# A change to a kernel

A Trainium2 kernel in Tile. Each change is traced through the code before it is run; then its result is given, and at the end why.

## The inputs

From the reference program:

~~~python
D_MODEL = 1024
BATCH = 1
SEQ = 512
DEPTH = 1
CHUNK = 64
Q_BLOCK = 128
SB_HEADS = 8
SB_HEAD_DIM = 64
SB_WIDTH = SB_HEADS * SB_HEAD_DIM
HG_HEADS = 4
HG_HEAD_DIM = 128
HG_WIDTH = HG_HEADS * HG_HEAD_DIM
N_BRANCH = 2
D_FF = 4 * D_MODEL
IN_COLS = 3 * SB_WIDTH + 4 * HG_WIDTH + N_BRANCH * D_MODEL
EPS = 1e-6
DEPTH_2 = 2
GRID_W = 64
CTX_LEN = 256
N_MIXERS = 2
N_A = (DEPTH_2 + 1) // 2
N_B = DEPTH_2 // 2
MLA_HEADS = 8
QK_NOPE = 128
QK_ROPE = 64
V_DIM = 128
QK_DIM = QK_NOPE + QK_ROPE
Q_LORA = 384
KV_LORA = 256
ROPE_THETA = 10000.0
GM_CHUNK = 128
GM_GROUPS = 8
GM_HALF = 2 * D_MODEL
GM_GROUP_DIM = GM_HALF // GM_GROUPS
FFN_HIDDEN = 4 * D_MODEL
N_MOD = 6
_drawn_inputs = setup_inputs
def setup_inputs(seed=0):
    out = dict(first_inputs(seed))
    for name, value in second_inputs(seed + 1).items():
        if name != "x":
            out[name + "_2"] = value
    return out
def setup_inputs(seed=0):
    import zlib
    import numpy as np
    out = dict(_drawn_inputs(seed))
    spreads = {}
    factors = {'b_gate': 6.064,
     'lb_logits': 2.766,
     'hg_norm_g': 3.349,
     'ctx_2': 4.913,
     'norm_mix_g_2': 3.259,
     'mla_q_a_norm_2': 8.0,
     'mla_kv_a_norm_2': 8.0,
     'mla_q_norm_2': 8.0,
     'mla_k_norm_2': 8.0,
     'gm_ln_g_2': 5.454,
     'gm_ln_b_2': 24.207,
     'gm_bs_2': 5.698,
     'norm_ffn_g_2': 4.561}
    for name, (base, spread) in spreads.items():
        noise = np.random.default_rng([zlib.crc32(name.encode()), seed]).standard_normal(out[name].shape)
        drawn = base * np.exp(spread * noise) if base else spread * noise
        out[name] = __import__('jax').numpy.asarray(drawn.astype(out[name].dtype))
    for name, factor in factors.items():
        out[name] = (out[name] * factor).astype(out[name].dtype)
    return out
~~~

## The kernel

This version passes the check below. Parts that the changes do not touch are left out, as marked.

~~~python
from contextlib import ExitStack, contextmanager
import numpy as np
import concourse.bass as bass
import concourse.tile as tile
from concourse import mybir
F32 = mybir.dt.float32
F32R = mybir.dt.float32r
BF16 = mybir.dt.bfloat16
U8 = mybir.dt.uint8
U32 = mybir.dt.uint32
I32 = mybir.dt.int32
AF = mybir.ActivationFunctionType
ALU = mybir.AluOpType
AX = mybir.AxisListType
PSUM = bass.MemoryType.PSUM
T = 512
TC = 256
EPS = 1e-6
ORDER = """
H0f0 S0f1 S0f2 S0f0 S0a S0z0 S0t0 S0z1 S0z2 S0t1 S0t2 S0z3 S0z4 S0t3 S0v0 H0f1 H0f2 S0t4 H0f3 S1f2 H0a H0c S1f1
S0z5 S0z6 H0b H0d H0e H0l7 H0l4 H0l1 S1f0 H0l5 H0l2 S0t5 S0t6 H0l0 H0l6 H0l3 S0z7 H0o H0p H0r S0t7 S0v1 S1a S1z0
S1t0 S1z1 S1t1 S1z2 S1t2 S1z3 S1t3 S1z4 S1z5 S1v0 S1t4 S1t5 H2f2 S1z6 S1z7 S2f0 S1t6 S2f1 S1t7 S2f2 S1v1 S2a
S2z0 S2t0 S3f1 S2z1 H1f1 S2z2 S2z3 S2t1 S2t2 S2t3 H1f0 S2z4 S2z5 S2v0 S2t4 S2t5 S2z6 S3f0 S2z7 H3f3 S2t6 H1f2
S2t7 H1f3 H1a H1c S2v1 H1b H1d H1e H1l7 S3f2 S3a H1l3 H2f3 S3z0 H1l2 S3t0 S3z1 H1l4 H1l6 S3z2 H3f0 H1l0 S3t1
S3t2 S3z3 S3t3 S3z4 S3v0 H1l5 S3z5 S3t4 H1l1 S3t5 S3z6 S3t6 H2f1 H1o H1p B4 S3z7 S3t7 H2f0 H2a H1r H2c H2b H2d
H2e H2l7 H2l4 S3v1 H3f2 A0 B5 H2l6 G0 H2l1 A1 H3f1 G1 H2l5 H3a H2l0 H2l3 H2l2 H3c H3b H3d H3e H3l3 H3l2 H3l7 A2
H3l1 H3l0 G2 H3l4 A3 H3l6 G3 H3l5 H3o A6 H2o A4 H2p G4 H3p H2r A5 G5 G6 B0 H3r M0 B7 A7 G7 B1 B3 M1 B2 M2 M3 M4
B6 M5 M6 M7
"""
TAGS = dict(sb=6, hg=16, gate=7)
LATER = (15, 32, 14, 26, 7, 26, 8, 29, 8, 40, 10, 31, 14, 40, 5, 29)
ADA = ((2, 2, 3, 4, 5, 6, 8, 8, 9, 9, 10, 11, 12, 13, 14, 15, 18, 19, 20, 21, 22, 23, 25, 26, 27, 28, 29, 30, 31, 32, 33, 34, 36, 37, 38, 39, 40, 41, 42, 43, 44, 45, 46, 47, 48, 50, 51, 51), (4, 5, 6, 7, 8, 9, 10, 11, 12, 13, 14, 15, 16, 17, 18, 19, 20, 21, 22, 23, 24, 25, 26, 27, 28, 29, 30, 31, 32, 33, 34, 35, 36, 37, 38, 39, 40, 41, 42, 43, 44, 45, 46, 47, 48, 49, 50, 51))
WARM = 9
FAST = (False, True)
MIXED = ("m0 m1 m2 p0 m3 p1 m4 p2 m5 p3 m6 m7", "m0 m1 p0 m2 p1 m3 m4 p2 m5 p3 m6 m7")
HALF = (slice(0, TC), slice(TC, T))
LEVELS = (64, 32, 16, 8, 4, 2, 1)
COLS = (
    ("g1", 8), ("bg", 16), ("lba", 4), ("lbb", 4), ("hgg", 4), ("g2", 8), ("gf", 8),
    ("ab0", 48), ("ab1", 48), ("nm0", 8), ("nm1", 8), ("nf0", 8), ("nf1", 8),
    ("qan", 3), ("kvan", 2), ("qnn", 1), ("qnp", 1), ("knn", 1), ("knp", 1), ("lng", 16), ("lnb", 16),
)
COL = {}
_at = 0
for _n, _w in COLS:
    COL[_n] = _at
    _at += _w
NCOL = _at
def cut(rs, c):
    return [(h[:, c], l[:, c]) for h, l in rs]
BANKS = dict(k="P", K="PO", q="P", Q="P", v="PO", t="O", a="O", w="P")
BEGIN = "a0 a1 z0 k0 k1 a2 k2 z2 q0 q1 z1 q2 n0 q3 v0 n1 Q2 Q0 K0 v1 K2 v2"
UNITS = ("s0 t0 s1 m0 v0* t1 v1* m1 v2* v3* p0 t2 v4* v5* K1* Q1* p1 o0 o1 o2 p2 o3",
# ... lines 54 to 56 left out
MAN = ""
TAIL = "t0 t1 t2 p0 p1 p2 w3"
ENG = dict(scale="P", kr="DP", kp="DP", pt="D", v="D", k="D", cos="P")
CTX = (20, 22, 25, 26, 27, 28, 30)
class Kernel:
    def __init__(self, ctx, tc, aps, tap=None):
        self.ctx, self.tc, self.nc, self.a = ctx, tc, tc.nc, aps
        self.tap = tap or (lambda *x: None)
    def S(self, n=T, dt=F32, name="t"):
        return self.sp.tile([128, n], dt, tag="s", name=name)
    def H(self, name="t"):
        return self.hp.tile([128, TC], F32, tag="h", name=name)
    def F(self, n=T, dt=F32, name="f", tag="f"):
        return self.fp.tile([128, n], dt, tag=tag, name=name, bufs=self.tags.get(tag))
    def P(self, name="ps"):
        return self.pp.tile([128, 512], F32, tag="ps", name=name)
    def O(self, name="po"):
        return self.pp.tile([128, 512], F32, tag="po", name=name)
    def Q(self, name="pq", tag="pq"):
        return self.pq.tile([128, 512], F32, tag=tag, name=name, bufs=self.banks[tag])
    @contextmanager
    def phase(self, name, banks, **tags):
        tc = self.tc
        with tc.tile_pool(name=f"f{name}", bufs=1, reuse_waits="tile") as self.fp, ExitStack() as es:
            self.tags, self.banks = tags, banks
            self.pq = es.enter_context(tc.tile_pool(name=f"q{name}", bufs=1, space=PSUM, reuse_waits="tile"))
            yield
    def col(self, name, i=0):
        c = COL[name] + i
        return self.cols[:, c:c + 1]
    def tt(self, out, a, b, op, eng=None):
        (eng or self.nc.vector).tensor_tensor(out=out, in0=a, in1=b, op=op)
    def stt(self, out, a, s, b, op0, op1, eng=None):
        (eng or self.nc.vector).scalar_tensor_tensor(out=out, in0=a, scalar=s, in1=b, op0=op0, op1=op1)
    def act(self, out, x, func, scale=1.0, bias=0.0, **k):
        self.nc.scalar.activation(out=out, in_=x, func=func, scale=scale, bias=bias, **k)
    def split_into(self, hi, lo, x, gain=None, eng=None):
        nc = self.nc
        if gain is None:
            nc.scalar.copy(hi, x)
            self.tt(lo, x, hi.bitcast(F32), ALU.subtract, eng)
        else:
            self.act(hi, x, AF.Copy, scale=gain)
            self.stt(lo, x, gain, hi.bitcast(F32), ALU.mult, ALU.subtract)
    def split(self, x, gain=None, n=T, tag=None, eng=None):
        if tag is None:
            hi, lo = self.S(n, F32R, "hi"), self.S(n, F32R, "lo")
        else:
            hi, lo = self.F(n, F32R, "hi", tag), self.F(n, F32R, "lo", tag)
        self.split_into(hi, lo, x, gain, eng)
        return hi, lo
    def wraw(self, src):
        n = src.shape[-1]
        raw = self.wp.tile([128, 1024], F32, tag="wr", name="wr")[:, :n]
        self.last_load = self.nc.sync.dma_start(raw, src)
        return raw
    def wload(self, src):
        n = src.shape[-1]
        raw = self.wraw(src)
        hi = self.wp.tile([128, 1024], F32R, tag="wh", name="wh")[:, :n]
        lo = self.wp.tile([128, 1024], F32R, tag="wl", name="wl")[:, :n]
        self.split_into(hi, lo, raw)
        return hi, lo
    def wkeep(self, src):
        raw, out = self.wraw(src), []
        for i in range(2):
            w = self.split(raw[:, 512 * i:512 * i + 512], tag="f")
            out += self.wsplit(w, 4)
        return out
    def wsplit(self, w, k, c=128):
        hi, lo = w
        return [(hi[:, i * c:(i + 1) * c], lo[:, i * c:(i + 1) * c]) for i in range(k)]
    def mm3(self, out, ls, rs, start=True, stop=True, **k):
        n = len(ls)
        for i, ((lh, ll), (rh, rl)) in enumerate(zip(ls, rs)):
            for j, (l, r) in enumerate(((lh, rh), (lh, rl), (ll, rh))):
                self.nc.tensor.matmul(out, l, r, start=start and i == j == 0, stop=stop and i == n - 1 and j == 2, **k)
                self.tick(out.shape[-1])
    def region(self):
        self.due, self.open = [], self.tc.manual_schedule(engines={mybir.EngineType.PE})
        self.open.__enter__()
    def region_end(self):
        while self.due:
            self.due.pop(0)[1]()
        self.open.__exit__(None, None, None)
        self.due = self.open = None
    def later(self, n, f):
        self.due.append([n, f])
    def tick(self, n):
        if self.due:
            for d in self.due:
                d[0] -= n / 256
            for d in [d for d in self.due if d[0] <= 0]:
                self.due.remove(d)
                d[1]()
    def soon(self):
        return self.tc.high_priority(offset=400)
    def mm(self, out, l, r, start=True, stop=True):
        self.nc.tensor.matmul(out, l, r, start=start, stop=stop)
    def recip(self, out, x):
        self.nc.vector.reciprocal(out=out, in_=x)
    class Sum:
        def __init__(self, k, n=T, gains=None):
            self.k, self.n, self.gains, self.acc = k, n, gains, []
# ... lines 161 to 174 left out
        def half(self, x, z, m):
            k, g = self.k, self.gains
            sq = k.H("sq")
            k.act(sq, x[:, HALF[z]], AF.Square)
            a = [y[:, HALF[z]] for y in self.acc]
            k.tt(a[0], a[0], sq, ALU.add)
            if g is not None:
                k.stt(a[1], sq, g[:, m, 1:2], a[1], ALU.mult, ALU.add)
        def collect(self, out, z):
            k, n = self.k, len(self.acc)
            for i, x in enumerate(self.acc):
                for t in range(2):
                    c = slice(TC * z + 128 * t, TC * z + 128 * t + 128)
                    r = k.ones[:, 0:2] if n == 1 else k.sel[:, 2 * i:2 * i + 2]
                    k.mm(out[:, 2 * t:2 * t + 2], x[:, c], r, i == t == 0, i == n - 1 and t == 1)
    def small(self, n=8, dt=F32, name="c"):
        return self.cp.tile([128, 16], dt, tag="c", name=name)[:, :n]
    def sums(self, acc, n=T, bank=None):
        ps = (bank or self.P)()
        for t in range(n // 128):
            self.mm(ps[:, 2 * t:2 * t + 2], acc[:, 128 * t:128 * t + 128], self.ones[:, 0:2])
        return ps[:, :n // 64]
    def rsqrt(self, out, x, d):
        v = self.nc.vector
        a = self.small(16, name="ra")[:, :x.shape[1]]
        v.tensor_scalar(out=a, in0=x, scalar1=1.0 / d, scalar2=EPS, op0=ALU.mult, op1=ALU.add)
        self.newton(out, a)
    def newton(self, out, a):
        b = self.small(16, name="rb")[:, :a.shape[1]]
        self.nc.vector.tensor_scalar(out=out.bitcast(I32), in0=a.bitcast(I32), scalar1=-0.5, scalar2=1597463007.0,
                                     op0=ALU.mult, op1=ALU.add)
        for _ in range(3):
            self.tt(b, out, out, ALU.mult)
            self.stt(b, b, -0.5, a, ALU.mult, ALU.mult)
            self.stt(out, b, 1.5, out, ALU.add, ALU.mult)
    def spread(self, c, n=T, bank=None, i=0):
        k = n // 128
        d = self.S(n, name="diag")
        self.tt(d.rearrange("p (k c) -> p k c", c=128), self.ident[:, None, :].to_broadcast([128, k, 128]),
                c.rearrange("p (k two) -> p k two", two=2)[:, :, i:i + 1].to_broadcast([128, k, 128]), ALU.mult)
        ps = (bank or self.P)()
        self.mm(ps[:, :n], self.ones, d)
        return ps[:, :n]
    def rstd(self, acc, d, n=T, bank=None):
        c = self.small()[:, :n // 64]
        self.rsqrt(c, self.sums(acc, n, bank), d)
        return self.spread(c, n, bank)
    def mod_gain(self, norm, m, which):
        o = self.kp.tile([128, 8], F32, tag=f"mg{self.uid}", name="mg")
        self.uid += 1
        sc = m[:, 8 * which:8 * which + 8]
        c = COL[norm]
        self.stt(o, sc, 1.0, self.cols[:, c:c + 8], ALU.add, ALU.mult)
        return o
    def first(self, ps, ws, xs):
        for c in HALF:
            todo = [(i, x, p, w) for i, x in enumerate(cut(xs, c)) for p, w in zip(ps, ws)]
            for i, x, p, w in sorted(todo, key=lambda t: ps.index(t[2])) if c is HALF[1] else todo:
                self.mm3(p[:, c], w[i:i + 1], [x], i == 0, i == len(xs) - 1)
        self.region_end()
    def down(self, srcs, rs, bank, residual, sums, done, whole=4, begun={}):
        for m in range(whole):
            ps = begun[m][0] if m in begun else bank()
            for i, src in enumerate(srcs[m] if m not in begun else ()):
                self.mm3(ps, self.wsplit(self.wload(src), 8), rs[8 * i:8 * i + 8], i == 0, i == len(srcs[m]) - 1)
            x = residual(m, ps, slice(0, T))
            sums.add(x, m)
        todo = [(m, i) for m in range(whole, 8) for i in range(len(srcs[m]))]
        when, self.edge = LATER[4 * self.edge:4 * self.edge + 4], self.edge + 1
        kept = {}
        self.region()
        for z, c in enumerate(HALF):
            cols = self.O()
            for m in range(whole, 8)[::1 - 2 * z]:
                ps = bank()[:, :TC]
                order = list(enumerate(srcs[m]))[::1 - 2 * z]
                for i, src in order:
                    if z == 0:
                        kept[m, i] = self.wkeep(src) if (m, i) != todo[-1] else self.wsplit(self.wload(src), 8)
                    self.mm3(ps, kept[m, i], cut(rs[8 * i:8 * i + 8], c), i == order[0][0], i == order[-1][0])
                last = m == (7 if z == 0 else whole)
                with self.soon():
                    x = residual(m, ps, c)
                    sums.half(x, z, m)
                if not last:
                    continue
                def norm(z=z, cols=cols, when=when):
                    with self.soon():
                        sums.collect(cols, z)
                        then = done(z, cols)
                        def spread():
                            with self.soon():
                                r = self.spread(then[0], TC, self.P, then[2])
                            then[1](r)
                        self.later(when[2 * z + 1], spread)
                self.later(when[2 * z], norm)
    def renorm(self, norm, m, which):
        state = []
        def done(z, cols):
            if not state:
                self.xs = [(self.S(T, F32R, "hl"), self.S(T, F32R, "hl")) for _ in range(8)]
                state.append(self.mod_gain(norm, m, which + 1))
            c = self.small()[:, :4]
            self.rsqrt(c, cols[:, :4], 1024)
            return (c, lambda r: self.modulate(self.xs, self.x, r, state[0], m[:, 8 * which:8 * which + 8], HALF[z]), 0)
        return done
    def modulate(self, out, xs, r, gains, shifts, c):
        for k in range(8):
            t = self.H("mod")
            self.stt(t, xs[k][:, c], gains[:, k:k + 1], r, ALU.mult, ALU.mult)
            hi, lo = (x[:, c] for x in out[k])
            if k % 2:
                self.act(t, t, AF.Identity, bias=shifts[:, k:k + 1])
                self.nc.scalar.copy(hi, t)
                self.tt(lo, t, hi.bitcast(F32), ALU.subtract, self.nc.gpsimd)
            else:
                self.act(hi, t, AF.Identity, bias=shifts[:, k:k + 1])
                self.stt(lo, t, shifts[:, k:k + 1], hi.bitcast(F32), ALU.add, ALU.subtract)
    def context(self):
        nc, a, mc = self.nc, self.a, self.m[2]
        cx, sc = [], self.Sum(self, TC)
        for k in range(8):
            x = self.F(TC, name="cx", tag="cx")
            nc.sync.dma_start(x, a["ctxT"][k])
            sc.add(x)
            cx.append(x)
        yield
        r = self.rstd(sc.acc[0], 1024, TC)
        xc = [(self.F(TC, F32R, "hl", "xc"), self.F(TC, F32R, "hl", "xc")) for _ in range(8)]
        self.modulate(xc, cx, r, self.mod_gain("nm0", mc, 1), mc[:, 0:8], slice(0, TC))
        yield
        hi, lo, pe = self.S(T, F32R, "ckv"), self.S(T, F32R, "ckv"), self.S(name="pe")
        raw, ss = [], self.Sum(self, TC)
        for i in range(2):
            ps = self.P()[:, :TC]
            self.mm3(ps, self.wsplit(self.wload(a["wkv_a"][i]), 8), xc)
            ss.add(ps)
            t = self.H("ckv")
            self.act(t, ps, AF.Copy, scale=self.col("kvan", i))
            raw.append(t)
            yield
        ps = self.P()[:, :TC]
        self.mm3(ps, self.wsplit(self.wload(a["wkv_a"][2]), 8), xc)
        self.act(pe[:, TC:], ps, AF.Square)
        self.act(pe[:, :TC], ps, AF.Copy, scale=self.col("knp"))
        yield
        r = self.rstd(ss.acc[0], 256, TC)
        c = []
        for i in range(2):
            self.tt(raw[i], raw[i], r, ALU.mult)
            self.split_into(hi[:, HALF[i]], lo[:, HALF[i]], raw[i])
            c.append((hi[:, HALF[i]], lo[:, HALF[i]]))
        self.ctx_kv = c, pe[:, :TC], pe[:, TC:]
    def ada_begin(self):
        nc, a = self.nc, self.a
        self.sc = []
        for i in range(2):
            t = self.F(1024, F32, "silu", "silu")
            nc.sync.dma_start(t, a["cc"][i:i + 1, :].to_broadcast([128, 1024]))
            for j in range(2):
                v = t[:, j * 512:(j + 1) * 512]
                s = self.S(name="sg")
                self.act(s, v, AF.Sigmoid)
                self.tt(v, v, s, ALU.mult)
            self.sc.append(t)
    def ada(self, layer, lo, hi):
        nc = self.nc
        for n in range(lo, hi):
            w = self.wp.tile([128, 1024], F32, tag="wr", name="ada")
            nc.sync.dma_start(w, self.a["ada"][layer, n])
            outs = [(self.m[layer], self.sc[0])]
            if layer == 0 and n < 16:
                outs.append((self.m[2], self.sc[1]))
            for m, s in outs:
                d = self.F(1024, BF16, "adaj", "adaj")
                nc.vector.scalar_tensor_tensor(out=d, in0=w, scalar=1.0, in1=s, op0=ALU.mult, op1=ALU.mult,
                                               accum_out=m[:, n:n + 1])
        c = COL[f"ab{layer}"]
        for m in ([self.m[0]] if layer == 0 else [self.m[1]]):
            self.tt(m[:, lo:hi], m[:, lo:hi], self.cols[:, c + lo:c + hi], ALU.add)
        if layer == 0 and lo < 16:
            h = min(hi, 16)
            self.tt(self.m[2][:, lo:h], self.m[2][:, lo:h], self.cols[:, c + lo:c + h], ALU.add)
    def block_sums(self, xs, eng=None):
        B = [[] for _ in range(7)]
        a0, a1 = HALF
        add, sub = ALU.add, ALU.subtract
        def step(k):
            x, y = (self.S(name="bx") for _ in range(2))
            for z, (h, l) in ((x, xs[k]), (y, xs[k + 4])):
                self.tt(z, h.bitcast(F32), l.bitcast(F32), add, eng)
            out = [(self.F(TC, F32R, "bh", "cb"), self.F(TC, F32R, "bl", "cb")) for _ in range(3)]
            out.append(tuple(z[:, a1] for z in xs[k]))
            t, u = (self.S(name="bt") for _ in range(2))
# ... lines 369 to 378 left out
    def seven(self, w, w_next, B, eng):
# ... lines 380 to 386 left out
        def pair(*parts):
            h, l = (self.wp.tile([128, 1024], F32R, tag=t, name=t) for t in ("wh", "wl"))
            for i, p in enumerate(parts):
                c = slice(512 * i, 512 * i + 512)
                self.split_into(h[:, c], l[:, c], p)
            return [self.wsplit((h[:, 512 * i:512 * i + 512], l[:, 512 * i:512 * i + 512]), 4) for i in range(len(parts))]
        self.tt(s3, a11, a21, sub, eng)
        self.tt(s1, a21, a22, add, eng)
# ... lines 395 to 402 left out
        u = [self.S(name="u") for _ in range(2)]
        k = dict(skip_group_check=True)
        self.mm3(x[:, a0], w11, B[0], True, True)
        nc.scalar.copy(p, x[:, a0])
        self.mm3(y[:, a1], w3, B[6], True, False)
        self.mm3(y[:, a0], w1, B[4], False, True)
        nc.scalar.copy(s, y)
        self.mm3(x[:, a1], w2, B[5], False, True, **k)
# ... lines 411 to 419 left out
        return u
    def mlp(self, w1, w2, xs, residual, scale=None, extra=None, down=None, halves=True, fast=None):
        step = [0]
        def tick():
            if extra:
                extra(step[0])
                step[0] += 1
# ... lines 427 to 450 left out
        def ff2(g, acts, tiles=range(8)):
            if g == 3 and down:
                self.down([[w2[g * 8 + m]] for m in range(8)], acts, self.Q, residual, *down)
                return
            for m in tiles:
                w = self.wload(w2[g * 8 + m])
                ps = self.Q()
                self.mm3(ps, self.wsplit(w, 8), acts)
                x = residual(m, ps, slice(0, T))
                if g == 3:
                    self.nc.sync.dma_start(self.a["out"][m], x)
                tick()
        def ff1_fast(g, j, r):
            u = self.seven(w1[g * 8 + j], w1[g * 8 + j + 4], B, fast)
            for i in (1, 0):
                self.stt(u[i], u[i], 0.0, u[i], ALU.max, ALU.mult)
                r[j + 4 * i] = self.split(u[i], tag="f")
                tick()
        if fast:
            B, sums = self.block_sums(xs)
            late = []
            acts = ff1(0, lambda j: late.append(sums(j - 3)) if 3 <= j < 7 else None)
            for f in late:
                f()
            for g in range(3):
                nx = [None] * 8
                for what in (MIXED[0] if g == 0 else MIXED[1]).split():
                    i = int(what[1])
                    if what[0] == "p":
# ... lines 480 to 490 left out
    def run(self):
        nc, tc, ctx, a = self.nc, self.tc, self.ctx, self.a
        self.uid, self.edge, self.due = 0, 0, None
        self.kp = kp = ctx.enter_context(tc.tile_pool(name="const", bufs=1))
        self.wp = ctx.enter_context(tc.tile_pool(name="w", bufs=3))
        self.sp = ctx.enter_context(tc.tile_pool(name="s", bufs=30))
        self.cp = ctx.enter_context(tc.tile_pool(name="c", bufs=12))
        self.dp = ctx.enter_context(tc.tile_pool(name="d", bufs=1, space=bass.MemoryType.DRAM))
        self.pp = ctx.enter_context(tc.tile_pool(name="ps", bufs=2, space=PSUM))
        self.cols = kp.tile([128, NCOL], F32, tag="cols", name="cols")
        self.ones = kp.tile([128, 128], F32, tag="ones", name="ones")
        nc.vector.memset(self.ones, 1.0)
        self.eps = kp.tile([128, 1], F32, tag="eps", name="eps")
        nc.vector.memset(self.eps, EPS)
        self.ident = kp.tile([128, 128], F32, tag="ident", name="ident")
        self.sel = kp.tile([128, 8], F32, tag="sel", name="sel")
        self.m = m0, m1, mc = [kp.tile([128, 48], F32, tag=f"m{i}", name="m") for i in range(3)]
        with self.phase("a", dict(wT=3, o=1), xs=16, qv=8, hm=2, rs=1, lb=1, **TAGS):
            self.mixer_one()
        self.hp = ctx.enter_context(tc.tile_pool(name="h", bufs=6))
        with self.phase("b", dict(pq=4), f=32, relu=2, silu=2, adaj=1, cx=8, xc=16):
            self.mlp_one()
        with self.phase("c", dict(pl=2, pc=1, o=1), cs=2, pe0=1, kd=1, ckv0=4, v=13, qpe=4, qn=5, k=16, pt=4,
                        pr=4, sm=6, rq=2):
            self.mla(m0, mc)
        with self.phase("d", dict(pq=4), f=34, relu=3, silu=2, adaj=1):
            self.mla_out(m0)
            self.tap("x2", self.x)
            self.modulated_mlp(0, m0)
        self.tap("x3", self.x)
        with self.phase("e", dict(pq=4), f=44, big=3, st=4, mv=4, rv=4, b=2):
            self.gmlp(m1)
        self.tap("x4", self.x)
        with self.phase("f", dict(pq=4), f=32, relu=4, cb=24):
            self.modulated_mlp(1, m1)
    def mlp_one(self):
        nc, a, h = self.nc, self.a, self.x
        xs = [self.split(h[m], self.col("g2", m)) for m in range(8)]
        self.tap("h", h)
        ssq, r2 = self.ss, []
        def scale():
            if not r2:
                r = self.S(name="rstd")
                nc.scalar.copy(r, self.rstd(ssq.acc[0], 1024))
                r2.append(r)
            return r2[0]
        self.ada_begin()
        g2 = self.kp.tile([128, 16], F32, tag="g2", name="g2").rearrange("p (k two) -> p k two", two=2)
        nc.vector.memset(g2[:, :, 0:1], 1.0)
        gf = self.cols[:, COL["gf"]:COL["gf"] + 8].unsqueeze(2)
        self.tt(g2[:, :, 1:2], gf, gf, ALU.mult)
        m0 = self.m[0]
        def residual(m, ps, c):
            self.tt(h[m][:, c], h[m][:, c], ps, ALU.add)
            return h[m]
        ctx = self.context()
        def extra(i):
            for n in range(48):
                if ADA[0][n] == i:
                    self.ada(0, n, n + 1)
            if i in CTX:
                next(ctx, None)
        self.c1 = self.kp.tile([128, 8], F32, tag="c1", name="c1")
        gs = self.kp.tile([128, 8], F32, tag="gh", name="gh")
        def done(z, cols):
            if z == 0:
                self.xs = [(self.S(T, F32R, "hl"), self.S(T, F32R, "hl")) for _ in range(8)]
                self.tt(gs, self.mod_gain("nm0", m0, 1), self.cols[:, COL["gf"]:COL["gf"] + 8], ALU.mult)
            a, e, v = self.small(4), self.small(4), self.nc.vector
            v.tensor_scalar(out=a, in0=cols[:, :4], scalar1=1.0 / 1024, scalar2=None, op0=ALU.mult)
            a1, a2 = (a.rearrange("p (t two) -> p t two", two=2)[:, :, i:i + 1] for i in range(2))
            v.tensor_scalar(out=a1, in0=a1, scalar1=EPS, scalar2=None, op0=ALU.add)
            self.stt(a2, a1, EPS, a2, ALU.mult, ALU.add)
            self.newton(e, a)
            v.tensor_copy(out=self.c1[:, 4 * z:4 * z + 4], in_=e)
            return e, lambda r: self.modulate(self.xs, h, r, gs, m0[:, 0:8], HALF[z]), 1
        self.h = h
        self.mlp(a["ff1"], a["ff2"], xs, residual, scale, extra,
                 (self.Sum(self, gains=g2), done), False)
        self.tap("h2", h)
    def mixer_one(self):
# ... lines 572 to 574 left out
        for m in (0, 4, 8):
            parts[m] = [self.wp.tile([128, 1024], d, tag=t, name=t) for t, d in (("wr", F32), ("wh", F32R), ("wl", F32R))]
            ws[m] = parts[m][1:]
        x = [self.S(name="x") for _ in range(8)]
        with tc.manual_schedule(engines={mybir.EngineType.SP}):
            nc.sync.dma_start(self.cols, a["cols"])
            for k in range(8):
                c = slice(128 * k, 128 * k + 256)
                nc.sync.dma_start(x[k], a["xT"][k])
                for m, (raw, _, _) in parts.items() if k % 2 == 0 else ():
                    nc.sync.dma_start(raw[:, c], a["w_in"][m][:, c])
            nc.sync.dma_start(self.ident, a["ident"])
        ps = self.O()
        for _ in range(WARM):
# ... lines 589 to 601 left out
        def norm():
            if not state:
                state["r"] = self.S(name="rstd")
                nc.scalar.copy(state["r"], self.rstd(ssq.acc[0], 1024, bank=self.O))
            return state["r"]
        def feat(m, name="u", tag="f"):
            ps = pre.pop(m, None)
            if ps is None:
                w = self.wload(a["w_in"][m])
                ps = self.P()
                self.mm3(ps, self.wsplit(w, 8), xs)
            t = self.F(name=name, tag=tag)
            self.tt(t, ps, norm(), ALU.mult)
            return t
# ... lines 616 to 628 left out
        def gate(b, m):
            t = gates[b, m] = feat(28 + 8 * b + m, "gate", "gate")
            self.act(t, t, AF.Sigmoid, bias=self.col("bg", 8 * b + m))
# ... lines 632 to 697 left out
        def turn(h, i):
            if i == 0:
                bank = [self.Q("wT", "wT") for _ in range(3)]
                s["wT"] = [bank[0], bank[1], bank[2], bank[1][:, 384:]]
            b = s["b", h, i]
            for j in range(i + 1):
                nc.tensor.transpose(s["wT"][j][:, 128 * (i - j):128 * (i - j) + 128], b[:, 128 * j:128 * j + 128],
                                    self.ident)
# ... lines 706 to 721 left out
        def qkv(i):
            s[i] = feat(4 * i + p, "qkv", "sb")
# ... lines 724 to 747 left out
        ca, cb = (self.cols[:, COL[n]:COL[n] + 4] for n in ("lba", "lbb"))
# ... lines 749 to 758 left out
    def hgrn(self, h, do, feat, out):
        nc, lb, oml, masks, reset, s = self.nc, self.lb, self.oml, self.masks, self.reset, {}
        C3 = lambda x: x.rearrange("p (c t) -> p c t", t=128)
        def fiqg(i):
            s[i] = feat(12 + 4 * i + h, "fiqg", "hg")
# ... lines 764 to 795 left out
        def edges():
            q, k, b = s[2], s["k"], s["b"]
            eb = self.F(name="eb", tag="hg")
            self.act(eb, b, AF.Exp)
            qe = self.F(name="qe", tag="hg")
            self.tt(qe, q, eb, ALU.mult)
            d = self.F(name="d", tag="hg")
            b3 = C3(b)
            self.tt(C3(d), b3[:, :, 127:128].to_broadcast([128, 4, 128]), b3, ALU.subtract)
            self.act(d, d, AF.Exp)
            self.tt(d, d, k, ALU.mult)
            s.update(eb=eb, qe=qe, d=d)
        def turn():
            d = s["d"]
            kt = self.O("kt")
            for j in range(3):
                nc.tensor.transpose(kt[:, 128 * j:128 * j + 128], d[:, 128 * j:128 * j + 128], self.ident)
            kd = self.F(name="kd", tag="hg")
            nc.scalar.copy(kd[:, :384], kt[:, :384])
            s["kd"] = kd
        def states():
            kd, v, eb = s["kd"], s["v"], s["eb"]
            sp = self.O("sp")
            for j in range(3):
                self.mm(sp[:, 128 * j:128 * j + 128], kd[:, 128 * j:128 * j + 128], v[j])
            st = self.F(name="st", tag="hg")
            nc.scalar.copy(st[:, 0:128], sp[:, 0:128])
            for j in range(1, 3):
                self.stt(st[:, 128 * j:128 * j + 128], st[:, 128 * j - 128:128 * j], eb[:, 128 * j + 127:128 * j + 128],
                         sp[:, 128 * j:128 * j + 128], ALU.mult, ALU.add)
            sT = self.F(name="sT", tag="hg")
            nc.gpsimd.memset(sT, 0.0)
            s.update(st=st, sT=sT)
        def level(l):
            q, k, b, sT = s[2], s["k"], s["b"], s["sT"]
            ps = self.O("sc")
            if l < 7:
                w = LEVELS[l]
                x = self.F(name="x", tag="hg")
                B = lambda y: y.rearrange("p (c t) -> p c t", t=2 * w)
                ref = B(b)[:, :, w - 1:w].to_broadcast([128, T // (2 * w), w])
                self.tt(B(x)[:, :, 0:w], ref, B(b)[:, :, 0:w], ALU.subtract, nc.gpsimd)
                self.tt(B(x)[:, :, w:], B(b)[:, :, w:], ref, ALU.subtract, nc.gpsimd)
                self.act(x, x, AF.Exp)
                self.tt(B(x)[:, :, 0:w], B(x)[:, :, 0:w], B(k)[:, :, 0:w], ALU.mult)
                self.tt(B(x)[:, :, w:], B(x)[:, :, w:], B(q)[:, :, w:], ALU.mult)
                ls = rs = x
            else:
                ls, rs = k, q
            for j in range(4):
                c = slice(128 * j, 128 * j + 128)
                self.mm(ps[:, c], ls[:, c], rs[:, c])
            nc.vector.copy_predicated(C3(sT), masks[l], C3(ps))
        def output():
            v, sT, st, qe = (s[i] for i in ("v", "sT", "st", "qe"))
            o = self.O("o")
            for j in range(4):
                c = slice(128 * j, 128 * j + 128)
                self.mm(o[:, c], v[j], sT[:, c], stop=j == 0)
                if j:
                    self.mm(o[:, c], st[:, 128 * j - 128:128 * j], qe[:, c], start=False)
            self.tap(f"ohr{h}", [o])
            ss = self.Sum(self)
# ... lines 859 to 862 left out
        def norm():
            c = s["c"] = self.small()
            self.rsqrt(c, self.sums(s["ss"], T, self.O), 128)
        def gated():
            oo = s["oo"]
            self.tt(oo, oo, self.spread(s["c"], T, self.O), ALU.mult)
            self.tt(oo, oo, s[3], ALU.mult)
            self.tap(f"ohg{h}", [oo])
            out[h] = oo
        n = f"H{h}"
        for i in range(4):
            do[f"{n}f{i}"] = lambda i=i: fiqg(i)
        for x, f in zip("acbdeopr", (gates, decay, edges, turn, states, output, norm, gated)):
            do[n + x] = f
        for l in range(8):
            do[f"{n}l{l}"] = lambda l=l: level(l)
    def residual(self, m, ps, gate, c):
        self.stt(self.x[m][:, c], ps, gate, self.x[m][:, c], ALU.mult, ALU.add)
        return self.x[m]
    def modulated_mlp(self, layer, m):
        nc, a = self.nc, self.a
        xs = self.xs
        if layer == 0:
            self.ada_begin()
        def residual(i, ps, c):
            return self.residual(i, ps, m[:, 40 + i:41 + i], c)
        def extra(i):
            for n in range(48):
                if layer == 0 and ADA[1][n] == i:
                    self.ada(1, n, n + 1)
        self.mlp(a["f1"][layer], a["f2"][layer], xs, residual, None, extra,
                 (self.Sum(self), self.renorm("nm1", self.m[1], 0)) if layer == 0 else None, fast=FAST[layer] and nc.vector)
    def mla(self, m, mc):
        nc, a = self.nc, self.a
        xs = self.xs
        self.saved = self.dp.tile([8, 128, T], F32, tag="saved", name="saved")
        cos, sin = self.F(name="cos", tag="cs"), self.F(name="sin", tag="cs")
        nc.sync.dma_start(cos, a["cos"])
        nc.sync.dma_start(sin, a["sin"])
        sel = self.sel
        swap = [(i + 16) % 32 for i in range(32)]
        used = {}
        def bank(kind):
            b = BANKS[kind]
            used["b" + kind] = n = used.get("b" + kind, -1) + 1
            return dict(P=self.P, O=self.O)[b[n % len(b)]]()
        def eng(kind):
            e = ENG[kind]
            used[kind] = n = used.get(kind, -1) + 1
            return dict(P=nc.gpsimd, D=nc.vector)[e[n % len(e)]]
        def rope(x):
            s = self.S(name="rot")
            nc.vector.stream_shuffle(s, x, swap)
            self.tt(s, s, sin, ALU.mult, nc.gpsimd)
            self.tt(x, x, cos, ALU.mult, eng("cos"))
            self.tt(x, x, s, ALU.add)
        pq = [self.Q("pl", "pl"), self.Q("pl", "pl"), self.Q("pc", "pc")]
        self.first(pq, [self.wsplit(self.wload(a["wkv_a"][i]), 8) for i in range(3)], xs)
        r = self.spread(self.c1)
        for k in range(8):
            self.stt(self.h[k], self.h[k], self.col("gf", k), r, ALU.mult, ALU.mult)
            nc.sync.dma_start(self.saved[k], self.h[k])
        self.tap("y1", self.h)
        del self.h, self.x
        NS = (T, TC)
        c, ss = [], self.Sum(self)
        for i in range(2):
            ss.add(pq[i])
            c.append(self.split(pq[i], self.col("kvan", i), tag="ckv0"))
        pe, pe2 = self.F(name="pe", tag="pe0"), self.S(name="pe2")
        self.act(pe2, pq[2], AF.Square)
        self.act(pe, pq[2], AF.Copy, scale=self.col("knp"))
        kv = [(c, pe), self.ctx_kv[:2]]
        rk, rk2, spe = (self.kp.tile([128, 12], F32, tag=n, name=n) for n in ("rk", "rk2", "spe"))
        rcq = self.kp.tile([128, 8], F32, tag="rcq", name="rcq")
        rb = rcq.rearrange("p (t two) -> p t two", two=2)[:, :, 0:1].to_broadcast([128, 4, 2])
        cq, sqq = [], self.Sum(self)
        def latent(i):
            ps = bank("a")
            self.mm3(ps, self.wsplit(self.wload(a["wq_a"][i]), 8), xs)
            sqq.add(ps)
            cq.append(self.split(ps, self.col("qan", i)))
            if i == 2:
                xs.clear()
        def query_settle():
            self.rsqrt(rcq, self.sums(sqq.acc[0], T), 384)
        kd = self.F(768, name="kd", tag="kd")
        def settle():
            nc.vector.memset(rk, 1.0)
            self.rsqrt(rk[:, :8], self.sums(ss.acc[0], T), 256)
            self.tt(rk2, rk, rk, ALU.mult)
            ps = self.P()
            for t in range(6):
                x = pe2[:, 128 * t:128 * t + 128] if t < 4 else self.ctx_kv[2][:, 128 * (t - 4):128 * (t - 4) + 128]
                self.mm(ps[:, 2 * t:2 * t + 2], x, sel[:, 6:8])
            nc.vector.tensor_copy(out=spe, in_=ps[:, :12])
            rope(pe)
        def turn_rot():
            for z in range(2):
                ps = self.O(name="pT")[:, :NS[z]]
                for t in range(NS[z] // 128):
                    nc.tensor.transpose(ps[:, 128 * t:128 * t + 128], kv[z][1][:, 128 * t:128 * t + 128], self.ident)
                nc.scalar.copy(kd[:, T * z:T * z + NS[z]], ps)
        self.o = []
        H = lambda x: x.rearrange("p (h c) -> p h c", h=2)
        B = lambda x: x.rearrange("p (j c) -> p j c", c=128)
# ... lines 969 to 1005 left out
        def key_turn(w, i):
            w.k[i] = []
            for src, gain in ((w.kr, self.col("knn")), (w.kp, None)):
                ps = bank("K")
                for j in range(4):
                    n = 2 * j + i if i < 2 else 2 * (4 + j % 2) + j // 2
                    nc.tensor.transpose(ps[:, 128 * j:128 * j + 128], B(src[n // 4])[:, n % 4], self.ident)
                w.k[i].append(self.split(ps, gain, tag="k", eng=None if gain is not None else eng("k")))
        def queries(w, t):
            if t == 0:
                w.wq = [self.wload(a["wq"][w.p][:, :768]), self.wload(a["wq"][w.p][:, 768:])]
                w.qr = [self.S(name="qr") for _ in range(3)]
            ps = bank("q")[:, :384]
            tt = slice(128 * t, 128 * t + 128)
            for k in range(3):
                g, s = w.wq[k // 2], slice(384 * (k % 2), 384 * (k % 2) + 384)
                self.mm3(ps, [(cq[k][0][:, tt], cq[k][1][:, tt])], [(g[0][:, s], g[1][:, s])], k == 0, k == 2)
            nc.scalar.copy(w.qr[t // 2][:, 256 * (t % 2):256 * (t % 2) + 256], ps[:, :256])
            nc.scalar.copy(w.qr[2][:, tt], ps[:, 256:])
# ... lines 1025 to 1074 left out
            def __init__(u, w, h, half):
                u.w, u.h, u.half = w, h, half
                u.probs = []
            def scores(u, i):
                w, h = u.w, u.h
                t = 2 * u.half + i
                tt = slice(128 * t, 128 * t + 128)
                if i == 0:
                    u.pc, u.pl = self.Q("pc", "pc"), []
                ps = self.Q("pl", "pl")
                u.pl.append(ps)
                q, qpe = [x[:, tt] for x in w.qn[h]], w.qpe[h][:, tt]
                for out, k, r in ((ps, *w.k[h]), (H(u.pc)[:, i], *[[H(y)[:, h] for y in x] for x in w.k[2]])):
                    for j, (x, y) in enumerate(((q[0], k[0]), (q[0], k[1]), (q[1], k[0]), (qpe, r[0]), (qpe, r[1]))):
                        self.mm(out, x, y, j == 0, j == 4)
# ... lines 1090 to 1105 left out
            def turn(u, j):
                if j == 0:
                    u.pt = []
                ps = bank("t")
                for b in range(2):
                    for i in range(2):
                        at = 256 * b + 128 * i
                        nc.tensor.transpose(ps[:, at:at + 128],
                                            u.probs[i][:, 128 * (2 * j + b):128 * (2 * j + b) + 128], self.ident)
                u.pt.append(self.split(ps, tag="pt", eng=eng("pt")))
# ... lines 1116 to 1134 left out
        os, self.begun = [], {}
        def early_split(i):
            os.append(self.split(self.o[i]))
        def early(i):
            m, g = divmod(i, 2)
            if g == 0:
                self.begun[m] = bank("w"), self.wsplit(self.wload(a["wo"][m]), 8)
            ps, w = self.begun[m]
            self.mm3(ps, w[3 * g:3 * g + 3], os[3 * g:3 * g + 3], g == 0, False)
        def do(seq, now, nxt, u, last):
            for x in seq:
# ... lines 1146 to 1158 left out
                elif w:
                    dict(k=lambda: keys(w, i), n=lambda: (key_norm, query_norm)[i](w), K=lambda: key_turn(w, i),
                         q=lambda: queries(w, i), Q=lambda: query_turn(w, i), v=lambda: values(w, i))[n]()
        begin, units = BEGIN.split(), [x.split() for x in UNITS]
        with self.tc.manual_schedule(engines={dict(P=mybir.EngineType.PE, A=mybir.EngineType.Activation, D=mybir.EngineType.DVE, O=mybir.EngineType.Pool)[x] for x in MAN}) if MAN else ExitStack():
            do(begin, None, pairs[0], None, None)
            last = None
            for p, w in enumerate(pairs):
                for i in range(4):
                    u = Unit(w, i // 2, i % 2)
                    do([x for x in units[i] if p or x[:2] not in begin or not x[2:]], w, pairs[p + 1] if p < 3 else None, u, last)
                    last = u
            do(TAIL.split(), pairs[3], None, None, last)
    def mla_out(self, m):
        nc = self.nc
        o = [None] * 8
        for i in (6, 7, 0, 1, 2, 3, 4, 5):
            o[i] = self.split(self.o[i], tag="f")
        self.x = []
        for i in range(8):
            x = self.S(name="x")
            nc.sync.dma_start(x, self.saved[i])
            self.x.append(x)
        for k, (ps, w) in self.begun.items():
            self.mm3(ps, w[6:], o[6:], False)
        self.down([[self.a["wo"][i]] for i in range(8)], o, self.Q,
                  lambda i, ps, c: self.residual(i, ps, m[:, 16 + i:17 + i], c), self.Sum(self), self.renorm("nf0", m, 3),
                  begun=self.begun)
    def gmlp(self, m):
        nc, a = self.nc, self.a
        xs = self.xs
        ws = self.F(1024, name="ws", tag="big")
        nc.sync.dma_start(ws, a["gws"])
        bs = self.F(1024, name="bs", tag="big")
        nc.sync.dma_start(bs, a["gbs"].to_broadcast([128, 1024]))
        rs = self.F(1024, name="rs", tag="big")
        v = [[None] * 4 for _ in range(4)]
        st = [self.F(24, name="st", tag="st") for t in range(4)]
        for n in range(4):
            ps = [self.Q() for _ in range(4)]
            wv = {}
            for kp, ts in (((0, (0, 1)), (1, (0, 1)), (2, (0, 1)), (0, (2, 3)), (1, (2, 3)), (2, (2, 3)), (3, range(4))) if n == 0
                           else [(kp, range(4)) for kp in range(4)]):
                if kp not in wv:
                    wv[kp] = self.wload(a["gw_v"][n, kp])
                hi, lo = wv[kp]
                for t in ts:
                    for i in range(2):
                        if n == 0 and kp == 3 and t == 3 and i == 1:
                            self.region_end()
                        xh, xl = xs[2 * kp + i]
                        c = slice(128 * t, 128 * t + 128)
                        self.mm3(ps[t], [(xh[:, c], xl[:, c])],
                                 [(hi[:, 512 * i:512 * i + 512], lo[:, 512 * i:512 * i + 512])],
                                 start=kp == 0 and i == 0, stop=kp == 3 and i == 1)
            for t in range(4):
                v[t][n] = self.F(name="v")
                self.act(v[t][n], ps[t], AF.Gelu)
                nc.vector.bn_stats(out=st[t][:, 6 * n:6 * n + 6], in_=v[t][n])
        for t in range(4):
            mv = self.F(2, name="mv", tag="mv")
            nc.vector.bn_aggr(out=mv, in_=st[t])
            s = self.F(2, name="rv", tag="rv")
            self.rsqrt(s[:, 0:1], mv[:, 1:2], 1)
            for n in range(4):
                nc.vector.tensor_scalar(out=v[t][n], in0=v[t][n], scalar1=mv[:, 0:1], scalar2=s[:, 0:1],
                                        op0=ALU.subtract, op1=ALU.mult)
        for i in range(2):
            ps = self.P()
            self.mm(ps, self.ones, ws[:, 512 * i:512 * i + 512])
            nc.scalar.copy(rs[:, 512 * i:512 * i + 512], ps)
        um = []
        for c in range(16):
            w = self.wload(a["gw_u"][c])
            ps = self.P()
            self.mm3(ps, self.wsplit(w, 8), xs)
            u = self.S(name="gu")
            self.act(u, ps, AF.Gelu)
            g = c // 2
            gs = slice(128 * g, 128 * g + 128)
            pm = self.Q()
            for t in range(4):
                self.mm(pm[:, 128 * t:128 * t + 128], v[t][c // 4][:, 128 * (c % 4):128 * (c % 4) + 128], ws[:, gs])
            b = self.F(128, name="b", tag="b")
            self.stt(b, rs[:, gs], self.col("lnb", c), bs[:, gs], ALU.mult, ALU.add)
            t = self.S(name="mx")
            t3, p3 = (y.rearrange("p (n q) -> p n q", q=128) for y in (t, pm))
            self.stt(t3, p3, self.col("lng", c), b[:, None, :].to_broadcast([128, 4, 128]), ALU.mult, ALU.add)
            self.tt(u, u, t, ALU.mult)
            self.tap(f"um{c}", [u])
            um.append(self.split(u, tag="f"))
        self.down([[a["gw_o"][i, g] for g in range(2)] for i in range(8)], um, self.Q,
                  lambda i, ps, c: self.residual(i, ps, m[:, 16 + i:17 + i], c), self.Sum(self),
                  self.renorm("nf1", m, 3), 6)
def _stat(w):
    k, m = w.shape
    return w.reshape(k // 128, 128, m // 128, 128).transpose(2, 1, 0, 3).reshape(m // 128, 128, k)
def _mov(w):
    k, n = w.shape
    return w.reshape(k // 256, 2, 128, n // 512, 512).transpose(3, 0, 2, 1, 4).reshape(n // 512, k // 256, 128, 1024)
def _down(w):
    return w.reshape(4, 8, 128, 8, 128).transpose(0, 3, 2, 1, 4).reshape(32, 128, 1024)
def _rope():
    half = 32
    inv = (np.float32(10000.0) ** (-np.arange(0, half, 2, dtype=np.float32) / np.float32(half))).astype(np.float32)
    row = np.repeat(np.arange(T // 64, dtype=np.float32), 64)
    col = np.tile(np.arange(64, dtype=np.float32), T // 64)
    ar, ac = row[:, None] * inv, col[:, None] * inv
    ang = np.concatenate([ar, ar, ac, ac], axis=1)
    sign = np.where((np.arange(64) // 16) % 2 == 0, -1.0, 1.0).astype(np.float32)
    return np.tile(np.cos(ang).T, (2, 1)), np.tile((np.sin(ang) * sign).T, (2, 1))
def layout(i):
# ... lines 1271 to 1276 left out
    d["cc"] = np.stack([i["c_2"][0], i["c_ctx_2"]])
    d["ada"] = i["ada_w_2"].transpose(0, 2, 1).reshape(2, 48, 128, 1024)
    d["wq_a"] = _stat(i["mla_wq_a_2"][0])
    wkv = i["mla_wkv_a_2"][0]
# ... lines 1281 to 1297 left out
    vec = dict(g1=i["norm1_g"][0], bg=i["b_gate"][0], lba=lb[0], lbb=lb[1], hgg=i["hg_norm_g"][0],
               g2=i["norm2_g"][0], gf=i["final_g"], ab0=i["ada_b_2"][0], ab1=i["ada_b_2"][1],
               nm0=i["norm_mix_g_2"][0], nm1=i["norm_mix_g_2"][1], nf0=i["norm_ffn_g_2"][0],
               nf1=i["norm_ffn_g_2"][1], qan=i["mla_q_a_norm_2"][0], kvan=i["mla_kv_a_norm_2"][0],
               qnn=qn[:128], qnp=np.tile(qn[128:], 2), knn=kn[:128], knp=np.tile(kn[128:], 2),
               lng=i["gm_ln_g_2"][0], lnb=i["gm_ln_b_2"][0])
# ... lines 1304 to 1313 left out
def kernel(**inputs):
    import concourse.bacc as bacc
    from concourse.bass_utils import run_bass_kernel_spmd
    nc = bacc.Bacc("TRN2", target_bir_lowering=False, num_devices=1)
    arrays = {f"in_{n}": x for n, x in layout({n: np.asarray(x) for n, x in inputs.items()}).items()}
    aps = {n[3:]: nc.dram_tensor(n, x.shape, mybir.dt.from_np(x.dtype), kind="ExternalInput").ap()
           for n, x in arrays.items()}
    aps["out"] = nc.dram_tensor("out_T", (8, 128, T), F32, kind="ExternalOutput").ap()
# ... lines 1322 to 1327 left out
~~~

## The check

Each version is built for the chip and then run in the instruction-level simulator with its race detector on. The run must end, and the outputs must be finite and agree with the reference within bounds. A version can fail by a data race, a semaphore race, a deadlock, NaN or inf, wrong values, a read of memory that it has not written, or a refusal by the build. The simulator fills memory that was never written with NaN and refuses most reads of bytes that still belong to an earlier tile. Tile gives a tile its slot at its first write; tiles of one tag take their slots in the order in which the code first writes them, while other ready work may be reordered; a deadlock over slots is found when the kernel is built. The race detector takes semaphore waits and drains, with what follows from them, as order. Queue order serves between TensorE's matmuls and transposes, except in the row-tile case below; on another engine it does not order a compute instruction's write after an earlier compute instruction's read, whatever the distance. It also counts as data races, when nothing orders them, two engines on one PSUM bank and 32-partition quadrant, reads included; two matmuls from different row tiles of one tiling mode into one bank and quadrant; and two Pool instructions in which different Q7 cores both read or both write the same 16 partitions, the cores being counted from each operand's start partition. A wait on an engine's compute instruction covers its earlier compute instructions. Most reads of SBUF or PSUM bytes last written under another tensor's name are refused, padding included.

## Change 1, to the kernel above

~~~diff
--- before.py
+++ after.py
@@ -29,9 +29,9 @@
 """
 TAGS = dict(sb=6, hg=16, gate=7)
 LATER = (15, 32, 14, 26, 7, 26, 8, 29, 8, 40, 10, 31, 14, 40, 5, 29)
-ADA = ((2, 2, 3, 4, 5, 6, 8, 8, 9, 9, 10, 11, 12, 13, 14, 15, 18, 19, 20, 21, 22, 23, 25, 26, 27, 28, 29, 30, 31, 32, 33, 34, 36, 37, 38, 39, 40, 41, 42, 43, 44, 45, 46, 47, 48, 50, 51, 51), (4, 5, 6, 7, 8, 9, 10, 11, 12, 13, 14, 15, 16, 17, 18, 19, 20, 21, 22, 23, 24, 25, 26, 27, 28, 29, 30, 31, 32, 33, 34, 35, 36, 37, 38, 39, 40, 41, 42, 43, 44, 45, 46, 47, 48, 49, 50, 51))
+ADA = ((2, 2, 3, 4, 5, 6, 8, 8, 9, 9, 10, 11, 12, 13, 14, 15, 18, 19, 20, 21, 22, 23, 25, 26, 27, 28, 29, 30, 31, 32, 33, 34, 36, 37, 38, 39, 40, 41, 42, 43, 44, 45, 46, 47, 48, 50, 51, 51), (9, 11, 13, 15, 17, 19, 21, 23, 25, 27, 29, 31, 33, 35, 37, 39, 41, 43, 45, 47, 49, 51, 53, 55))
 WARM = 9
-FAST = (False, True)
+FAST = (True, True)
 MIXED = ("m0 m1 m2 p0 m3 p1 m4 p2 m5 p3 m6 m7", "m0 m1 p0 m2 p1 m3 m4 p2 m5 p3 m6 m7")
 HALF = (slice(0, TC), slice(TC, T))
 LEVELS = (64, 32, 16, 8, 4, 2, 1)
@@ -117,8 +117,10 @@
         lo = self.wp.tile([128, 1024], F32R, tag="wl", name="wl")[:, :n]
         self.split_into(hi, lo, raw)
         return hi, lo
-    def wkeep(self, src):
+    def wkeep(self, src, wide=False):
         raw, out = self.wraw(src), []
+        if wide:
+            return self.wsplit(self.split(raw, n=1024, tag="big"), 8)
         for i in range(2):
             w = self.split(raw[:, 512 * i:512 * i + 512], tag="f")
             out += self.wsplit(w, 4)
@@ -232,7 +234,7 @@
             for i, x, p, w in sorted(todo, key=lambda t: ps.index(t[2])) if c is HALF[1] else todo:
                 self.mm3(p[:, c], w[i:i + 1], [x], i == 0, i == len(xs) - 1)
         self.region_end()
-    def down(self, srcs, rs, bank, residual, sums, done, whole=4, begun={}):
+    def down(self, srcs, rs, bank, residual, sums, done, whole=4, begun={}, wide=False):
         for m in range(whole):
             ps = begun[m][0] if m in begun else bank()
             for i, src in enumerate(srcs[m] if m not in begun else ()):
@@ -250,7 +252,7 @@
                 order = list(enumerate(srcs[m]))[::1 - 2 * z]
                 for i, src in order:
                     if z == 0:
-                        kept[m, i] = self.wkeep(src) if (m, i) != todo[-1] else self.wsplit(self.wload(src), 8)
+                        kept[m, i] = self.wkeep(src, wide and (m, i) == todo[0]) if (m, i) != todo[-1] else self.wsplit(self.wload(src), 8)
                     self.mm3(ps, kept[m, i], cut(rs[8 * i:8 * i + 8], c), i == order[0][0], i == order[-1][0])
                 last = m == (7 if z == 0 else whole)
                 with self.soon():
@@ -337,6 +339,11 @@
                 self.act(s, v, AF.Sigmoid)
                 self.tt(v, v, s, ALU.mult)
             self.sc.append(t)
+        self.silu = self.dp.tile([1, 1024], F32, tag="silu", name="silu")
+        nc.sync.dma_start(self.silu, self.sc[0][0:1, :])
+    def ada_again(self):
+        self.sc = [self.F(1024, F32, "silu", "silu")]
+        self.nc.sync.dma_start(self.sc[0], self.silu.to_broadcast([128, 1024]))
     def ada(self, layer, lo, hi):
         nc = self.nc
         for n in range(lo, hi):
@@ -513,12 +520,12 @@
         with self.phase("c", dict(pl=2, pc=1, o=1), cs=2, pe0=1, kd=1, ckv0=4, v=13, qpe=4, qn=5, k=16, pt=4,
                         pr=4, sm=6, rq=2):
             self.mla(m0, mc)
-        with self.phase("d", dict(pq=4), f=34, relu=3, silu=2, adaj=1):
+        with self.phase("d", dict(pq=4), f=32, relu=3, cb=24, silu=1, adaj=1):
             self.mla_out(m0)
             self.tap("x2", self.x)
             self.modulated_mlp(0, m0)
         self.tap("x3", self.x)
-        with self.phase("e", dict(pq=4), f=44, big=3, st=4, mv=4, rv=4, b=2):
+        with self.phase("e", dict(pq=4), f=40, big=3, st=4, mv=4, rv=4, b=2, silu=1, adaj=1):
             self.gmlp(m1)
         self.tap("x4", self.x)
         with self.phase("f", dict(pq=4), f=32, relu=4, cb=24):
@@ -883,11 +890,11 @@
         nc, a = self.nc, self.a
         xs = self.xs
         if layer == 0:
-            self.ada_begin()
+            self.ada_again()
         def residual(i, ps, c):
             return self.residual(i, ps, m[:, 40 + i:41 + i], c)
         def extra(i):
-            for n in range(48):
+            for n in range(len(ADA[1])):
                 if layer == 0 and ADA[1][n] == i:
                     self.ada(1, n, n + 1)
         self.mlp(a["f1"][layer], a["f2"][layer], xs, residual, None, extra,
@@ -1227,8 +1234,13 @@
             ps = self.P()
             self.mm(ps, self.ones, ws[:, 512 * i:512 * i + 512])
             nc.scalar.copy(rs[:, 512 * i:512 * i + 512], ps)
+        self.ada_again()
         um = []
+        todo = list(range(len(ADA[1]), 48))
         for c in range(16):
+            for n in todo[:2 if c % 2 else 1]:
+                self.ada(1, n, n + 1)
+            del todo[:2 if c % 2 else 1]
             w = self.wload(a["gw_u"][c])
             ps = self.P()
             self.mm3(ps, self.wsplit(w, 8), xs)
@@ -1249,7 +1261,7 @@
             um.append(self.split(u, tag="f"))
         self.down([[a["gw_o"][i, g] for g in range(2)] for i in range(8)], um, self.Q,
                   lambda i, ps, c: self.residual(i, ps, m[:, 16 + i:17 + i], c), self.Sum(self),
-                  self.renorm("nf1", m, 3), 6)
+                  self.renorm("nf1", m, 3), 6, wide=True)
 def _stat(w):
     k, m = w.shape
     return w.reshape(k // 128, 128, m // 128, 128).transpose(2, 1, 0, 3).reshape(m // 128, 128, k)
~~~

### Trace

1. The hunks, in order.
 - `ADA[1]` shrinks from 48 entries to 24 (9, 11, ..., 55), and `FAST[0]` becomes True.
 - `wkeep` gains `wide`: one hi/lo pair of 1024 columns under tag `big`.
 - `down` gains `wide`, applied to `todo[0]` only.
 - `ada_begin` stores row 0 of `self.sc[0]` in a DRAM tile `silu`; `ada_again` reloads it, broadcast, into one `silu` tile.
 - Phase d: `f` 34 to 32, `cb=24` added, `silu` 2 to 1. Phase e: `f` 44 to 40, `silu=1, adaj=1` added.
 - `modulated_mlp` calls `ada_again` and loops over `len(ADA[1])`.
 - `gmlp` calls `ada_again`, spreads columns 24..47 over its 16 trips, and passes `wide=True`.

2. Which columns of `m[1]` exist before they are read? In layer 0, `n` runs 0..23 at steps 9 + 2n: n=0 at 9, n=15 at 39, n=23 at 55. The fast path ticks twice per `p` (4 per group) and once per `m` tile (8 per group), so 16 per group and 48 over three groups. With 8 ticks for group 0 that makes 56 steps, 0..55, and the last entry falls on the last step. The tick inside `ff1` is left out. The plain path agrees, with 8 per `ff1` group over four groups and 24 from `ff2`, 56 as well; `g == 3 and down` returns before any tick. On the printed lines column 23 is written, with no step to spare.

3. The readers of those columns. `renorm("nm1", self.m[1], 0)` takes columns 0..15, produced by step 39. The gates in `gmlp`'s `down` take 16..23, produced by step 55. `renorm("nf1", m, 3)` takes 24..39 and layer 1 takes 40..47. `todo` holds 24 items; even `c` takes 1 and odd `c` takes 2: c=0 does 24, c=1 does 25 and 26, c=8 does 36, c=15 does 46 and 47. Eight pairs of 3 empty it exactly. The slice in the `for` is a copy, so the later `del` disturbs nothing. Each `ada` also adds its bias over `[lo:hi]` once.

4. Does `ada_again` read defined bytes? In `ada_begin`, both halves of both `sc` tiles are multiplied by their sigmoid before `nc.sync.dma_start(self.silu, self.sc[0][0:1, :])`. Shapes are [1,1024] on both sides, and every partition of `sc[0]` holds the same row, so row 0 suffices. `self.silu` is a pool tile of `self.dp`, opened for the whole run, so the write-then-read is tracked as for `saved`; the Trainium skill's DMA page says only a completion wait orders such a pair, and that wait is Tile's to generate. The repeated source is a broadcast on the read side, which that page allows. Layer 1 uses only `sc[0]`: `outs` gets the second entry only for `layer == 0`, so a list of one is enough. `mlp_one` is the sole remaining caller of `ada_begin`.

5. The `silu` and `adaj` tags. Phase d creates one `silu` tile, phase e one. `adaj` is one slot, reused in DVE order with tracked releases. Every tag used in e (`big`, `st`, `mv`, `rv`, `b`, `silu`, `adaj`, `f`) has a count.

6. Are 32 `f` slots enough in phase d? `mla_out` splits eight `o` tiles: 16. `down` with whole=4 has todo (4,0)..(7,0); three go through `wkeep` at 4 tiles each, 12, and the last uses `wload`. 28 in all. In the fast loop the current group's acts take 16 and the next group's 16: 32. In the final `down`, 16 + 12 = 28. Closed by the count.

7. Are 40 enough in phase e? `v` takes 16, then `um` adds two per trip while four `v` tiles die after each four trips: c=3 gives 16+8=24, c=7 12+16=28, c=11 8+24=32, c=15 4+32=36. In `down` with whole=6, todo is (6,0),(6,1),(7,0),(7,1): (6,0) goes to `big`, (7,1) to `wload`, the middle two take 4 each. 32+8=40, exact, with every `v` dead by then.

8. Could the wide pair hang on `big`? The three slots hold `ws`, `bs`, `rs`, each [128,1024] F32, the same 4096 bytes. Their last readers are `pm`'s matmuls and the `stt` into `b` at c=15, both ahead of the region that `down` opens. None of those waits for `kept`, and six whole tiles come between. Two of three slots are taken. `wsplit(...,8)` yields eight 128-column pairs, the form `wload` would give. The copy to F32R on ScalarE and the subtract on VectorE are the existing operations, only wider.

9. Does the fast path read `self.xs` too early in layer 0? `mla_out` leaves its region open, with the second half's modulate perhaps still in `due`. `block_sums(xs)` is called before `ff1(0, ...)`, but its visible work sits in `step(k)`, started by `sums(j - 3)` for j from 3; `first` ends the region. Its remaining lines and `ff1` are left out. Layer 1 arrives from `gmlp`'s `down` in that very state, with the same `LATER` mechanism, and `self.edge` still counts four edges. The first `ada` at step 9 comes after that.

10. Is there an S or PSUM shortage in layer 0? Eight `x` and sixteen `xs` tiles make 24 of 30, as in layer 1. The later `renorm` allocates 16 more, when the last readers of old `xs` (the views in `B`) belong to group 3's production, which precedes `down`. Banks are `pq=4` plus 2 and 2 in both phases, eight altogether.

11. `relu=3` in d against `relu=4` in f. Could `seven` or `ff1` hold four relu tiles at once? The plain `ff1` ran with 3 in d and 2 in b. The buffers of `seven` are partly left out; the printed ones are `wh`/`wl` of `wp`, `u` from S, and `p`, `s` unseen. This stays an unseen point, not a finding.

12. Space. Phase d: 64 + 6 + 24 + 4 + 2 = 100 KiB with 2 KiB relu tiles. Phase b, over the same outer pools, holds 64 + 4 + 8 + 2 + 8 + 16 = 102 KiB. Phase e goes down: `f` gives back 8 KiB and 6 KiB come in. No phase becomes the largest.

13. Values. Layer 0 reorders the products of its first linear layer through seven block products with split hi/lo operands; sums stay fp32, so the change is rounding, some of it magnified by subtraction. Weight blocks `w1[g*8+j]` and `w1[g*8+j+4]` are indexed alike for either layer.

14. Weighing. No printed line yields a certain fault. The riskiest access is the read of `m[1]` column 23 as a gate, closed by step 55 being the last of 56 ticks; next is the exact 40 of tag `f`. What remains is the unseen use of `relu` in the fast path and the rounding of layer 0. The forecast is a pass.

Verdict before the run: it passes the check (chance of passing: 78 in 100).

### Result

The version passed the check. It also gave the right result on a Trainium2 chip.

## Why change 1 passed

A near version deadlocked:

~~~text
DeadlockException: Deadlock detected!
Tile hi_16671 (needed by I-16673, InstTensorCopy from kernel.py::96) is waiting for a slot of tag 'f' of pool 'fe' (bufs=40); all of that tag's slots are held by hi_15379, hi_15436, hi_15488, hi_15545, hi_15597, hi_15654, hi_15706, hi_15763, hi_15815, hi_15872, hi_15924, hi_15981, hi_16033, hi_16090, hi_16142, hi_16199, hi_16598, hi_16602, hi_16632, hi_16636, lo_15380, lo_15437, lo_15489, lo_15546, lo_15598, lo_15655, lo_15707, lo_15764, lo_15816, lo_15873, lo_15925, lo_15982, lo_16034, lo_16091, lo_16143, lo_16200, lo_16599, lo_16603, lo_16633, lo_16637.
[cut]
~~~

From that version to this one:

~~~diff
--- before.py
+++ after.py
@@ -118,6 +118,8 @@
         self.split_into(hi, lo, raw)
         return hi, lo
-    def wkeep(self, src):
+    def wkeep(self, src, wide=False):
         raw, out = self.wraw(src), []
+        if wide:
+            return self.wsplit(self.split(raw, n=1024, tag="big"), 8)
         for i in range(2):
             w = self.split(raw[:, 512 * i:512 * i + 512], tag="f")
@@ -233,5 +235,5 @@
                 self.mm3(p[:, c], w[i:i + 1], [x], i == 0, i == len(xs) - 1)
         self.region_end()
-    def down(self, srcs, rs, bank, residual, sums, done, whole=4, begun={}):
+    def down(self, srcs, rs, bank, residual, sums, done, whole=4, begun={}, wide=False):
         for m in range(whole):
             ps = begun[m][0] if m in begun else bank()
@@ -251,5 +253,5 @@
                 for i, src in order:
                     if z == 0:
-                        kept[m, i] = self.wkeep(src) if (m, i) != todo[-1] else self.wsplit(self.wload(src), 8)
+                        kept[m, i] = self.wkeep(src, wide and (m, i) == todo[0]) if (m, i) != todo[-1] else self.wsplit(self.wload(src), 8)
                     self.mm3(ps, kept[m, i], cut(rs[8 * i:8 * i + 8], c), i == order[0][0], i == order[-1][0])
                 last = m == (7 if z == 0 else whole)
@@ -1260,5 +1262,5 @@
         self.down([[a["gw_o"][i, g] for g in range(2)] for i in range(8)], um, self.Q,
                   lambda i, ps, c: self.residual(i, ps, m[:, 16 + i:17 + i], c), self.Sum(self),
-                  self.renorm("nf1", m, 3), 6)
+                  self.renorm("nf1", m, 3), 6, wide=True)
 def _stat(w):
     k, m = w.shape
~~~

The place that decides is tag `f` in phase e, cut to `f=40`. At `gmlp`'s `down`, `um` holds 16 hi/lo pairs, 32 tiles, all needed by both halves. With `whole=6`, `todo` is (6,0), (6,1), (7,0), (7,1). `kept` must hold weights for the second half too, so nothing is freed in between.

The near version sent (6,0) and (6,1) through the plain `wkeep`, four `f` tiles each: 32 + 8 = 40. Block (7,0) then needed a 41st. The message names this: `hi_16671` waits for tag `f` of pool `fe`, whose 40 holders are 16 hi and 16 lo of `um` plus four hi and four lo from `hi_16598` to `lo_16637`. That these eight are blocks (6,0) and (6,1) is likely, from their ids and the loop order.

In the passing version `wide and (m, i) == todo[0]` sends (6,0) to `tag="big"`. (6,1) and (7,0) take eight `f` tiles, and (7,1) uses `wload`: exactly 40. The pair takes two of the three `big` slots, free once the `pm` matmuls read `ws` and the `stt` into `b` reads `rs` and `bs` for the last time, before any kept block. The rule, that a slot returns only after its tile's last access, here a read, fits the code's loop and the message.

The trace in hindsight. Step 7 decided it, with its count of 32 + 8 = 40 in tag `f`, and step 8 closed the move to `big`. Step 14 put column 23 of `m[1]` ahead of the exact 40, but both were traced. Step 2 rested partly on the left-out tick inside `ff1`, step 9 on left-out lines of `block_sums` and `ff1`, and step 11 left `relu=3` open. The passing run settles that these hold in the simulator, and that layer 0's reordered arithmetic stays within the bounds; the separate chip run also gave the right result. The trace named no second fault.

To carry over. When a change lowers a tag's `bufs`, count the tiles of that tag live together at its fullest point, here the 32 of `um` plus every weight block kept in `f`, and check that tiles moved to another tag find slots whose last readers come earlier.
